# A change to a kernel

A Trainium2 kernel in Tile. Each change is traced through the code before it is run; then its result is given, and at the end why.

## The inputs

From the reference program:

~~~python
D_MODEL = 2048
BATCH = 1
SEQ = 256
DEPTH = 1
BLK = 128
EPS = 1e-6
NEG = -1e30
TINY = 1e-30
FORCE = 1e4
A_DILATIONS = (1, 4, 16)
A_WINDOWS = (128, 512, 2048)
A_GROUPS = 3
A_HEADS = 4
A_HD = 128
B_HEADS = 16
B_KV = 2
B_REP = B_HEADS // B_KV
B_HD = 64
CMP_LEN = 32
CMP_STRIDE = 16
CMP_HIDDEN = 128
SLC_LEN = 64
N_SEL = 16
WIN = 512
N_BRANCH = 2
X_HEADS = 4
X_HD = 128
N_MEM = 256
PEER_HEADS = 8
PEER_DK = 256
N_KEYS = 128
N_EXPERTS = N_KEYS * N_KEYS
PEER_TOPK = 16
PEER_V_SCALE = 0.25
A_QKV_COLS = 3 * A_GROUPS * A_HEADS * A_HD
B_Q_COLS = B_HEADS * B_HD
B_KV_COLS = 3 * 2 * B_KV * B_HD
B_GATE_COLS = B_HEADS * 3
MERGE_COLS = N_BRANCH * D_MODEL
IN_COLS = A_QKV_COLS + B_Q_COLS + B_KV_COLS + B_GATE_COLS + MERGE_COLS
SPLITS = [A_QKV_COLS, A_QKV_COLS + B_Q_COLS, A_QKV_COLS + B_Q_COLS + B_KV_COLS, A_QKV_COLS + B_Q_COLS + B_KV_COLS + B_GATE_COLS]
kernel_name = 'hybrid_dilated_nsa_peer_block'
_drawn_inputs = setup_inputs
def setup_inputs(seed: int = 0) -> dict:
    key = jax.random.key(seed)
    ks = jax.random.split(key, 25)
    L, D = DEPTH, D_MODEL
    def nrm(k, shape, scale):
        return jax.random.normal(k, shape, jnp.float32) * scale
    def gain(k, shape):
        return 1.0 + 0.01 * jax.random.normal(k, shape, jnp.float32)
    return {
        'x': nrm(ks[0], (BATCH, SEQ, D), 1.0),
        'mem': nrm(ks[1], (BATCH, N_MEM, D), 1.0),
        'norm_mix': gain(ks[2], (L, D)),
        'w_in': nrm(ks[3], (L, D, IN_COLS), D ** -0.5),
        'w_cmp_k1': nrm(ks[4], (L, CMP_LEN * B_HD, CMP_HIDDEN), (CMP_LEN * B_HD) ** -0.5),
        'w_cmp_k2': nrm(ks[5], (L, CMP_HIDDEN, B_HD), CMP_HIDDEN ** -0.5),
        'pe_cmp_k': nrm(ks[6], (L, CMP_LEN, B_HD), 0.1),
        'w_cmp_v1': nrm(ks[7], (L, CMP_LEN * B_HD, CMP_HIDDEN), (CMP_LEN * B_HD) ** -0.5),
        'w_cmp_v2': nrm(ks[8], (L, CMP_HIDDEN, B_HD), CMP_HIDDEN ** -0.5),
        'pe_cmp_v': nrm(ks[9], (L, CMP_LEN, B_HD), 0.1),
        'w_up_a': nrm(ks[10], (L, A_HEADS * A_HD, D), (A_HEADS * A_HD) ** -0.5),
        'w_up_b': nrm(ks[11], (L, B_HEADS * B_HD, D), (B_HEADS * B_HD) ** -0.5),
        'w_out': nrm(ks[12], (L, D, D), D ** -0.5),
        'norm_x': gain(ks[13], (L, D)),
        'norm_mem': gain(ks[14], (L, D)),
        'w_xq': nrm(ks[15], (L, D, X_HEADS * X_HD), D ** -0.5),
        'w_xkv': nrm(ks[16], (L, D, 2 * X_HEADS * X_HD), D ** -0.5),
        'w_xo': nrm(ks[17], (L, X_HEADS * X_HD, D), (X_HEADS * X_HD) ** -0.5),
        'norm_ffn': gain(ks[18], (L, D)),
        'w_pq': nrm(ks[19], (L, D, PEER_HEADS * PEER_DK), D ** -0.5),
        'sub_keys1': nrm(ks[20], (L, N_KEYS, PEER_DK // 2), (PEER_DK // 2) ** -0.5),
        'sub_keys2': nrm(ks[21], (L, N_KEYS, PEER_DK // 2), (PEER_DK // 2) ** -0.5),
        'expert_u': nrm(ks[22], (L, N_EXPERTS, D), D ** -0.5),
        'expert_v': nrm(ks[23], (L, N_EXPERTS, D), PEER_V_SCALE),
        'norm_final': gain(ks[24], (D,)),
    }
def setup_inputs(seed=0):
    import zlib
    import numpy as np
    out = dict(_drawn_inputs(seed))
    spreads = {}
    factors = {'norm_mix': 5.828,
     'pe_cmp_k': 8.0,
     'norm_x': 8.0,
     'norm_mem': 8.0,
     'norm_ffn': 34.336,
     'norm_final': 32.179}
    for name, (base, spread) in spreads.items():
        noise = np.random.default_rng([zlib.crc32(name.encode()), seed]).standard_normal(out[name].shape)
        drawn = base * np.exp(spread * noise) if base else spread * noise
        out[name] = __import__('jax').numpy.asarray(drawn.astype(out[name].dtype))
    for name, factor in factors.items():
        out[name] = (out[name] * factor).astype(out[name].dtype)
    return out
~~~

## The kernel

This version passes the check below. Parts that the changes do not touch are left out, as marked.

~~~python
from contextlib import ExitStack, contextmanager
import numpy as np
import concourse.bacc as _bacc
import concourse.bass as bass
import concourse.tile as tile
from concourse import mybir
from concourse.bass_utils import run_bass_kernel_spmd
F32 = mybir.dt.float32
R = mybir.dt.float32r
U32 = mybir.dt.uint32
AF = mybir.ActivationFunctionType
ALU = mybir.AluOpType
AX = mybir.AxisListType
PSUM = bass.MemoryType.PSUM
D = 2048
T = 256
KT = D // 128
EPS = 1e-6
NEG = -1e30
TINY = 1e-30
DIL = (1, 4, 16)
XSCALE = 128.0 ** -0.5
BSCALE = 0.125
# ... lines 24 to 34 stand in the diff
class Banks:
    def __init__(self, pool, tags):
        self.pool, self.tags, self.n = pool, tags, 0
    def tile(self, shape, dt, name):
        self.n += 1
        return self.pool.tile(shape, dt, name=name, tag=self.tags[(self.n - 1) % len(self.tags)])
def drain(gen):
    for _ in gen:
        pass
def setup(tc, I, out):
    c = Ctx()
    c.tc, c.nc, c.I, c.out = tc, tc.nc, I, out
    nc = c.nc
    c.guards = []
    def pool(name, bufs=1, space=None, side=None):
        kw = {}
        if space is not None:
            kw["space"] = space
        if side is not None:
            kw["side"] = side
        g = tc.tile_pool(name=name, bufs=bufs, **kw)
# ... lines 56 to 58 left out
    c.g_raw, c.rawp = pool("raw", 3)
    c.g_hl, c.hlp = pool("hl", 4)
    c.g_rp, c.rp = pool("rp")
    c.g_pp, c.pp = pool("ps", 1, PSUM)
    c.pj = Banks(c.pp, ["b0", "b1", "b2", "b3"])
    c.rfree = [f"rp{i}" for i in range(8)]
    c.bg = []
    c.n_tick, c.rate = 0, 1
    c.ident = c.cp.tile([128, 128], F32, name="ident")
    nc.gpsimd.dma_start(c.ident[:], I["cst"][:, 0:128])
    c.gains = c.cp.tile([128, 4, KT], F32, name="gains")
    nc.scalar.dma_start(c.gains[:], I["gains"])
    c.iota = c.cp.tile([128, 128], F32, name="iota")
    nc.gpsimd.dma_start(c.iota[:], I["cst"][:, 128:256])
# ... lines 73 to 75 left out
def rpage(c, shape, name):
    tag = c.rfree.pop(0)
    t = c.rp.tile(shape, R, name=name, tag=tag)
    return t, tag
def tick(c):
    c.n_tick += c.rate
    if c.n_tick < 1:
        return
    c.n_tick -= 1
    for g in list(c.bg):
        try:
            with c.tc.issue_after(c.last_sub):
                next(g)
            return
        except StopIteration:
            c.bg.remove(g)
def pipeline(items):
    depth = max(len(i) for i in items)
    for t in range(len(items) + depth - 1):
        for s in reversed(range(depth)):
            i = t - s
            if 0 <= i < len(items) and s < len(items[i]):
                items[i][s]()
        yield
def finish_bg(c):
    while c.bg:
        drain(c.bg.pop(0))
def split_unit(c, src, cols=512, raw=None, hl=None):
    nc = c.nc
    if raw is None:
        raw = c.rawp.tile([128, 2, 512], F32, name="raw", tag="raw")
    nc.sync.dma_start(raw[:, :, :cols], src)
    res = []
    for k in range(2):
# ... lines 110 to 114 left out
        nc.scalar.copy(h[:, :cols], raw[:, k, :cols])
        c.last_sub = nc.vector.tensor_sub(l[:, :cols], raw[:, k, :cols], h[:, :cols].bitcast(F32)).ins
        res.append((h, l))
    return res
def proj_tok(c, unit, nk, X, evac, cols=512):
    nc = c.nc
    ps = [c.pj.tile([128, 512], F32, name="pj") for _ in range(2)]
    for u in range(nk // 2):
        parts = split_unit(c, unit(u), cols)
        for k in range(2):
            kt = 2 * u + k
            h, l = parts[k]
            xh, xl = X(kt)
            for hf in range(2):
                s = slice(hf * 128, hf * 128 + 128)
# ... lines 130 to 133 left out
        tick(c)
    for hf in range(2):
        evac(hf, ps[hf])
def first_x(c, X):
    c.xz = c.cp.tile([128, 512], R, name="xz")
    c.nc.scalar.copy(c.xz[:, 0:256], X(0)[0].bitcast(F32))
    c.nc.scalar.activation(c.xz[:, 256:512], c.ident[:, 0:1].to_broadcast([128, 256]), AF.Copy, scale=0.0)
def proj_col(c, unit, nk, X, evac, step, pre=None):
    nc = c.nc
    ps = [c.pj.tile([128, 2, 256], F32, name="pj") for _ in range(2)]
    for u in range(nk // 2):
        if pre is not None:
            pre(u)
        parts = split_unit(c, unit(u))
        for k in range(2):
            kt = 2 * u + k
            h, l = parts[k]
            xh, xl = X(kt)
            for j in range(4):
                s = slice(j * 128, j * 128 + 128)
# ... lines 154 to 164 left out
def sumsq(c, ss, hf, nb, x, tmp):
    nc = c.nc
    if hf == 0:
        nc.scalar.activation(tmp[:, 0, :], x, AF.Square, accum_out=ss[:, hf, nb:nb + 1])
    else:
        nc.vector.scalar_tensor_tensor(tmp[:, 1, :], x, 1.0, x, ALU.mult, ALU.mult,
                                       accum_out=ss[:, hf, nb:nb + 1])
def rstd_of(c, ss, name):
    nc = c.nc
    ms = c.cp.tile([128, 2], F32, name=name + "_ms", tag="ms", bufs=2)
    rs = c.cp.tile([128, 2], F32, name=name + "_rs", tag="rs", bufs=2)
    nc.vector.reduce_sum(ms[:], ss[:], axis=AX.X)
    nc.vector.tensor_scalar(ms[:], ms[:], 1.0 / D, EPS, ALU.mult, ALU.add)
    nc.gpsimd.tensor_tensor(rs[:], ms[:], c.mhalf[:], op=ALU.pow)
    return rs
def rstd_row(c, rs, psp, pstag, name):
    nc = c.nc
    ps = psp.tile([128, 512], F32, name=pstag)
    for hf in range(2):
        nc.tensor.matmul(ps[:, hf * 128:hf * 128 + 128], rs[:, hf:hf + 1].to_broadcast([128, 128]), c.ident[:],
                         start=True, stop=True)
    row = c.cp.tile([128, 256], F32, name=name, tag="rsrow", bufs=2)
    nc.scalar.copy(row[:], ps[:, 0:256])
    return row
@contextmanager
def tc_after(c, insts):
    with ExitStack() as st:
        for i in insts:
            st.enter_context(c.tc.issue_after(i))
        yield
def new_ss(c, name):
    return c.cp.tile([128, 2, 4], F32, name=name, tag="ss", bufs=2)
def gain_T(c, src, dst, gi, nb, psp, pstag, qs=(0, 1)):
    nc = c.nc
    for q in qs:
        ps = psp.tile([128, 2, 256], F32, name=pstag)
        for k in range(2):
            o = (q * 2 + k) * 128
            for hf in range(2):
                nc.tensor.transpose(ps[:, k, hf * 128:hf * 128 + 128], src(hf)[:, o:o + 128], c.ident[:])
# ... lines 205 to 214 left out
def phase1(c):
    nc, I, pool = c.nc, c.I, c.pool
    c.g_p1, p1 = pool("p1")
    c.g_pr, pr = pool("pr", side="right")
    free = [(p1, f"pg{i}") for i in range(21)] + [(pr, f"pr{i}") for i in range(8)]
    def page(shape, name, dt=F32):
        p, tag = free.pop(0)
        return p.tile(shape, dt, name=name, tag=tag), (p, tag)
    scp, trp, pvp = Banks(c.pp, ["s0", "s1"]), Banks(c.pp, ["tr"]), Banks(c.pp, ["pv"])
    cst = I["cst"]
    tmp, tmp_s = page([128, 2, 512], "sqtmp")
    xs = [page([128, 2, 512], f"x{nb}") for nb in range(4)]
    for nb in range(4):
        for hf in range(2):
# ... lines 229 to 231 left out
    N = lambda kt: (nT[kt // 4][0][0][:, kt % 4, :], nT[kt // 4][1][0][:, kt % 4, :])
    xsrc = lambda hf, nb: xs[nb][0][:, hf, :]
    ss = new_ss(c, "ss0")
    for nb in range(4):
        last = gain_T(c, lambda hf, nb=nb: xsrc(hf, nb), N, 0, nb, c.pj, "pj")
    with tc_after(c, last):
        for nb in range(4):
# ... lines 239 to 243 left out
    tk = lambda: tick(c)
# ... lines 245 to 248 left out
    free.extend(s for _, s in xs)
# ... lines 250 to 270 left out
        for _ in range(6):
            yield
        for nb in range(4):
# ... lines 274 to 281 left out
        for nb in range(4):
# ... lines 283 to 300 left out
    free.extend(s for _, s in mem)
    attA, attB = pool("att", 2, side="right")
    ya = [page([128, 4, 256], "yah", R), page([128, 4, 256], "yal", R)]
    def item_a(hf, h, sh):
# ... lines 305 to 309 left out
        def scores():
            banks = [scp.tile([128, 2, 256], F32, name="sc") for _ in range(2)]
            sc = [banks[g // 2][:, g % 2, :nk] for g in range(3)]
            for g in range(3):
                nc.tensor.matmul(sc[g], aq[g][0][:, h, q0:q0 + 128], ak[g][0][:, h, 0:nk],
                                 start=True, stop=True)
            S = v["S"] = attB.tile([128, 4, 256], F32, name="S")
            st = v["st"] = attB.tile([128, 8], F32, name="st", bufs=4)
            for g in range(3):
                nc.vector.scalar_tensor_tensor(S[:, g, :nk], dmask[:, g, c0:], -A_SLOPES[g * 4 + h] / XSCALE,
                                               sc[g], ALU.mult, ALU.add)
            nc.vector.reduce_max(st[:, 0:1], S[:, 0:3, :nk], axis=AX.XY)
            nc.vector.tensor_scalar_mul(st[:, 1:2], st[:, 0:1], -XSCALE)
# ... lines 323 to 327 left out
        def flip():
            PT = v["PT"] = attB.tile([128, 8, 128], F32, name="PT")
            for i0 in range(0, len(pairs), 4):
                grp = pairs[i0:i0 + 4]
                tr = trp.tile([128, 4, 128], F32, name="tr")
# ... lines 333 to 335 left out
        def values():
            if h == 0:
                sh["pv"] = pvp.tile([128, 4, 128], F32, name="pv")
                sh["O"] = attB.tile([128, 4, 128], F32, name="O", bufs=1)
            pv = sh["pv"]
# ... lines 341 to 344 left out
        def out_t():
            tr = trp.tile([128, 4, 128], F32, name="tr")
# ... lines 347 to 352 left out
        for hf in range(2):
# ... lines 354 to 356 left out
        free.extend(s for _, s in aq + ak + av)
        yield
    c.bg.append(attn_a())
    c.rate = 0.5
# ... lines 361 to 376 left out
    def compress():
# ... lines 378 to 387 left out
        for which in range(2):
            w2s.append(attB.tile([128, 128], F32, name="w2"))
            nc.gpsimd.dma_start(w2s[-1][:], I["w2"][which])
            pes.append(attB.tile([128, 16], F32, name="pe"))
            nc.gpsimd.dma_start(pes[-1][:], I["pe"][which])
        yield
        for which in range(2):
            w1 = w1s[which]
            ps = trp.tile([128, 512], F32, name="tr")
            nc.tensor.matmul(ps[:, 0:256], perm[:], kvT[:, which, :], start=True, stop=True)
            X, X_s = page([128, 16, 32], "X")
# ... lines 399 to 410 left out
            hp = pvp.tile([128, 512], F32, name="pv")
# ... lines 412 to 436 left out
    def item_c(hf, sh):
        q0 = hf * 128
        v = {}
        def scores():
            cs = trp.tile([128, 16, 16], F32, name="tr")
            for r in range(8):
                nc.tensor.matmul(cs[:, 2 * r:2 * r + 2, :].rearrange("p a b -> p (a b)"),
                                 bq[r // 4][0][:, r % 4, q0:q0 + 128], kc[:], start=True, stop=True)
            Sc = v["Sc"] = attB.tile([128, 16, 16], F32, name="Sc", bufs=1)
            st = v["st"] = attB.tile([128, 2, 16], F32, name="cst16")
            nc.vector.scalar_tensor_tensor(Sc[:].rearrange("p a b -> p (a b)"), cs[:].rearrange("p a b -> p (a b)"),
                                           BSCALE, cmask[:, 128 + hf * 256:384 + hf * 256], ALU.mult, ALU.add)
            nc.vector.reduce_max(st[:, 0, :], Sc[:], axis=AX.X)
            nc.vector.tensor_sub(Sc[:], Sc[:], st[:, 0, :][:, :, None].to_broadcast([128, 16, 16]))
# ... lines 451 to 463 left out
            ct = trp.tile([128, 2, 128], F32, name="tr")
# ... lines 465 to 469 left out
    def item_b(hf, r, sh):
# ... lines 471 to 475 left out
        def scores():
            sc = [scp.tile([128, 2, 256], F32, name="sc") for _ in range(2)]
            for g in range(2):
                p = slice(g * 64, g * 64 + 64)
                for br in range(2):
                    nc.tensor.matmul(sc[g][:, br, :nk], bq[r // 4][0][p, r % 4, q0:q0 + 128],
                                     kvT[p, 2 + br, 0:nk], start=True, stop=True)
            S = v["S"] = attB.tile([128, 4, 256], F32, name="S")
            st = v["st"] = attB.tile([128, 4, 4], F32, name="stb")
            for g in range(2):
                nc.vector.scalar_tensor_tensor(
                    S[:, 2 * g:2 * g + 2, :nk], dmask[:, 3, c0:][:, None, :].to_broadcast([128, 2, nk]),
                    -B_SLOPES[g * 8 + r] / BSCALE, sc[g][:, :, :nk], ALU.mult, ALU.add)
            nc.vector.reduce_max(st[:, 0, :], S[:, :, :nk], axis=AX.X)
            nc.vector.tensor_scalar_mul(st[:, 1, :], st[:, 0, :], -BSCALE)
# ... lines 491 to 502 left out
        def flip():
            PT = v["PT"] = attB.tile([128, 8, 128], F32, name="PT")
            for i0 in range(0, len(pairs), 4):
                tr = trp.tile([128, 4, 128], F32, name="tr")
# ... lines 507 to 509 left out
        def values():
            if r % 4 == 0:
                sh["pv"] = pvp.tile([128, 4, 128], F32, name="pv")
            pv = sh["pv"]
# ... lines 514 to 526 left out
        c.rate = 0.5
        items = []
        for hf in range(2):
# ... lines 530 to 534 left out
    c.rate = 1
    mgen = {}
    for b in range(8):
        t = page([128, 2, 512], f"mg{b}")
        mg.append(t)
        def ev(hf, ps, t=t):
# ... lines 541 to 543 left out
    free.extend([s for _, s in bq] + [kvT_s, vtok_s, dmask_s, cmask_s])
# ... lines 545 to 550 left out
    xr = [page([128, 2, 512], f"xr{nb}") for nb in range(4)]
    for nb in range(4):
        nc.gpsimd.dma_start(xr[nb][0][:], I["x"][:, nb * 512:nb * 512 + 512].rearrange("(h p) f -> p h f", p=128))
# ... lines 554 to 561 left out
    def mix_T(nb):
        ga = mg[nb][0]
        for q in range(2):
            ps = trp.tile([128, 2, 256], F32, name="tr")
            for k in range(2):
                for hf in range(2):
                    o = (2 * q + k) * 128
                    nc.tensor.transpose(ps[:, k, hf * 128:hf * 128 + 128], ga[:, hf, o:o + 128], c.ident[:])
            split_ps(c, mx[nb][0][0][:, 2 * q:2 * q + 2, :], mx[nb][1][0][:, 2 * q:2 * q + 2, :], ps[:])
    for nb in range(4):
        ga, gb = mg[nb][0], mg[4 + nb][0]
        proj_tok(c, lambda u, b=nb: I["w_up_a"][b, u], 4, YA, gate_ev(ga))
        if nb:
            mix_T(nb - 1)
        proj_tok(c, lambda u, b=nb: I["w_up_b"][b, u], 8, YB, gate_ev(gb))
        for hf in range(2):
# ... lines 578 to 582 left out
    xk, xk_s = page([128, 4, 256], "xk")
    def last_mix():
        yield
        mix_T(3)
    c.rate = 1
    c.bg.append(last_mix())
    first_x(c, M)
    proj_col(c, lambda u: I["w_xkv"][0, u], KT, M, to_cols(xk, norm_m["row"]), tk)
    finish_bg(c)
    free.extend(s for _, s in mg + ya + yb)
    xv, xv_s = page([128, 2, 512], "xv")
    xq, xq_s = page([128, 4, 256], "xq")
    xn = [(page([128, 4, 256], f"xnh{i}", R), page([128, 4, 256], f"xnl{i}", R)) for i in range(4)]
# ... lines 596 to 599 left out
    for nb in range(4):
        proj_tok(c, lambda u, b=nb: I["w_out"][b, u], KT, MX, add_ev(xr[nb][0]))
        def x_T(nb=nb):
            gain_T(c, lambda hf: hsrc(hf, nb), XN, 1, nb, trp, "tr")
            if nb == 0:
                first_x(c, XN)
            for hf in range(2):
                sumsq(c, ssx, hf, nb, hsrc(hf, nb), tmp)
            if nb == 3:
                norm_x["rs"] = rstd_of(c, ssx, "nx")
                norm_x["row"] = rstd_row(c, norm_x["rs"], trp, "tr", "rowx")
# ... lines 611 to 614 left out
    def last_x():
        yield
        x_T()
    c.bg.append(last_x())
    xqp = []
    proj_col(c, lambda u: I["w_xq"][0, u], KT, XN, lambda i, ps: xqp.append(ps), tk)
# ... lines 621 to 626 left out
    for hf in range(2):
        q0 = hf * 128
        sc = [scp.tile([128, 2, 256], F32, name="sc") for _ in range(2)]
        for h in range(4):
            nc.tensor.matmul(sc[h // 2][:, h % 2, :], xq[:, h, q0:q0 + 128], xk[:, h, :], start=True, stop=True)
        S = attB.tile([128, 4, 256], F32, name="S")
        st = attB.tile([128, 4, 4], F32, name="stb")
        for i in range(2):
            nc.vector.reduce_max(st[:, 0, 2 * i:2 * i + 2], sc[i][:], axis=AX.X)
        nc.vector.tensor_scalar_mul(st[:, 1, :], st[:, 0, :], -XSCALE)
        for h in range(4):
            nc.scalar.activation(S[:, h, :], sc[h // 2][:, h % 2, :], AF.Exp, bias=st[:, 1, h:h + 1], scale=XSCALE,
                                 accum_out=st[:, 2, h:h + 1])
        nc.vector.reciprocal(st[:, 3, :], st[:, 2, :])
        xatt.append((S, st))
    proj_tok(c, lambda u: I["w_xkv"][1, u], KT, M, to_tok(xv, norm_m["rs"]))
    for hf in range(2):
# ... lines 644 to 646 left out
        for i0 in range(2):
            tr = trp.tile([128, 4, 128], F32, name="tr")
            for i in range(4):
                h, mt = 2 * i0 + i // 2, i % 2
                nc.tensor.transpose(tr[:, i, :], S[:, h, mt * 128:mt * 128 + 128], c.ident[:])
            (nc.scalar.copy if i0 else nc.vector.tensor_copy)(PT[:, 4 * i0:4 * i0 + 4, :], tr[:])
        pv = c.pj.tile([128, 4, 128], F32, name="pv")
        O = attB.tile([128, 4, 128], F32, name="O")
        for h in range(4):
            for mt in range(2):
                nc.tensor.matmul(pv[:, h, :], PT[:, 2 * h + mt, :], xv[:, mt, h * 128:h * 128 + 128],
                                 start=mt == 0, stop=mt == 1)
            if h % 2:
                nc.scalar.activation(O[:, h, :], pv[:, h, :], AF.Copy, scale=st[:, 3, h:h + 1])
            else:
                nc.vector.tensor_scalar_mul(O[:, h, :], pv[:, h, :], st[:, 3, h:h + 1])
        xatt[hf] = O
    for hf in range(2):
        q0 = hf * 128
        tr = Banks(c.pp, [("tr", "pv")[hf]]).tile([128, 4, 128], F32, name="tr")
        for h in range(4):
            nc.tensor.transpose(tr[:, h, :], xatt[hf][:, h, :], c.ident[:])
        split_ps(c, xo[0][0][:, :, q0:q0 + 128], xo[1][0][:, :, q0:q0 + 128], tr[:])
# ... lines 670 to 674 left out
    def f_T(nb):
        gain_T(c, lambda hf: hsrc(hf, nb), c.FN, 3, nb, trp, "tr")
        if nb == 0:
            first_x(c, c.FN)
        for hf in range(2):
            sumsq(c, ssf, hf, nb, hsrc(hf, nb), tmp)
        nc.sync.dma_start(c.h3[:, nb * 512:nb * 512 + 512].rearrange("(h p) f -> p h f", p=128), xr[nb][0][:])
    def last_f():
        yield
        f_T(3)
        c.rsf = rstd_of(c, ssf, "nf")
        c.rowf = rstd_row(c, c.rsf, trp, "tr", "rowf")
    for nb in range(4):
        proj_tok(c, lambda u, b=nb: I["w_xo"][b, u], 4, XO, add_ev(xr[nb][0]))
        if nb < 3:
            f_T(nb)
    c.rfree += [xo[0][1], xo[1][1]]
    fT += [rpage(c, [128, 2, 2, 256], f"f{i}") for i in (6, 7)]
    c.bg.append(last_f())
    c.pq0 = []
    proj_col(c, lambda u: I["w_pq"][0, u], KT, c.FN, lambda i, ps: c.pq0.append(ps), tk)
    finish_bg(c)
    attX.__exit__(None, None, None)
    for g in (c.g_p1, c.g_pr):
        g.__exit__(None, None, None)
def phase2(c):
    nc, I, pool = c.nc, c.I, c.pool
    g_s2, sp = pool("s2")
    g_ga, gap = pool("ga")
    g_w, wp = pool("wt")
# ... lines 705 to 711 stand in the diff
    selm = sp.tile([128, SELW], F32, name="selm")
    nc.gpsimd.dma_start(selm[:], I["sel"])
    grp = []
    o = 0
    for gi, (t0, n, k) in enumerate(GROUPS):
        cc = 128 // k
        grp.append({"t0": t0, "n": n, "k": k, "cc": cc, "mask": selm[:, o:o + k], "sum": selm[:, o + k:o + k + 128],
                    "idx": sp.tile([128, cc], U32, name=f"idx{gi}"), "gate": sp.tile([128, cc], F32, name=f"gate{gi}"),
                    "a": sp.tile([128, cc], F32, name=f"a{gi}"), "rs": sp.tile([128, 1], F32, name=f"rs{gi}")})
        o += k + 128
    identr = qp.tile([128, 128], R, name="identr")
    nc.scalar.copy(identr[:], c.ident[:])
    sk = qp.tile([128, 2, 128], F32, name="sk")
    nc.gpsimd.dma_start(sk[:], I["sub_keys"])
    rep = qp.tile([128, len(GROUPS), 128], F32, name="rep")
    nc.gpsimd.dma_start(rep[:], I["rep"])
    for gi, g in enumerate(grp):
        g["rep"] = rep[:, gi, :]
    v = qp.tile([128, 2, 16, 16], F32, name="v")
    ix = qp.tile([128, 2, 16, 16], U32, name="ix")
# ... lines 732 to 818 stand in the diff
            nc.tensor.transpose(ps[:], ef[:, i, :], c.ident[:])
            nc.scalar.copy(eT[i][:, hf * 128:hf * 128 + na], ps[:, 0:na])
        yield
    def paced(ins):
        c.tc.add_manual_dep(ins.ins, c.last_sub.name, SYNC, reason="pace")
    def rows(g):
        x = g["x"] = gap.tile([128, D], F32, name="gx", tag="gx", bufs=2)
        gn = gap.tile([128, D], F32, name="ga", tag="ga", bufs=GA)
        for k in range(g["k"]):
            paced(nc.gpsimd.dma_start(x[k * g["n"]:(k + 1) * g["n"], :], c.h3[g["t0"]:g["t0"] + g["n"], :]))
        paced(nc.gpsimd.dma_start(gn[:], I["norm_ffn"].to_broadcast([128, D])))
        return lambda: nc.vector.scalar_tensor_tensor(x[:], x[:], g["rs"][:], gn[:], ALU.mult, ALU.mult)
    def fetch(g, i, table, use):
        t = gap.tile([128, D], F32, name="ga", tag="ga", bufs=GA)
        paced(nc.gpsimd.indirect_dma_start(out=t[:], out_offset=None, in_=table,
                                           in_offset=bass.IndirectOffsetOnAxis(ap=g["idx"][:, i:i + 1], axis=0)))
        return lambda: use(g, i, t)
    def dot(g, i, t):
        nc.vector.scalar_tensor_tensor(t[:], t[:], 1.0, g["x"][:], ALU.mult, ALU.mult, accum_out=g["a"][:, i:i + 1])
        if i == g["cc"] - 1:
            nc.scalar.activation(g["a"][:], g["a"][:], AF.Gelu_apprx_tanh)
            nc.vector.tensor_mul(g["a"][:], g["a"][:], g["gate"][:])
    def add(g, i, t):
        if i == 0:
            if g is grp[0]:
                g["acc"] = gap.tile([128, D], F32, name="acc", tag="gx", bufs=2)[:]
            else:
                o = 6144 + D * (grp.index(g) - 1)
                g["acc"] = flat[:, o:o + D]
            nc.vector.tensor_scalar_mul(g["acc"], t[:], g["a"][:, 0:1])
        else:
            nc.vector.scalar_tensor_tensor(g["acc"], t[:], g["a"][:, i:i + 1], g["acc"], ALU.mult, ALU.add)
    steps = []
    for g in grp:
        steps.append(lambda g=g: rows(g))
# ... lines 854 to 859 stand in the diff
            wait.append(st())
            if len(wait) == GA:
                wait.pop(0)()
            yield
        for w in wait:
            w()
    gq = []
    def gtick():
        state["unit"] = state.get("unit", 0) + 1
        if not gq:
            return
        if "rate" not in state:
            state["rate"] = len(steps) / (504 - state["unit"])
            state["g"] = 0.0
        state["g"] += state["rate"]
        while state["g"] >= 1 and gq:
            state["g"] -= 1
            drainstep()
    def drainstep():
        try:
            next(gq[0])
        except StopIteration:
            gq.pop(0)
    def spread():
# ... lines 884 to 893 stand in the diff
                oh2 = sp.tile([128, 128], F32, name="oh2", bufs=6)
                nc.vector.tensor_scalar(oh1[:], c.iota[:], eT[0][:, n:n + 1], None, ALU.is_equal)
                nc.vector.tensor_scalar(oh2[:], c.iota[:], eT[1][:, n:n + 1], eT[2][:, n:n + 1],
                                        ALU.is_equal, ALU.mult)
                nc.tensor.matmul(gp[:, j, :], oh1[:], oh2[:], start=True, stop=True)
            gv = gp[:].rearrange("p n e -> p e n")
            ns = slice(n0, n0 + 4)
            Ea, Eb = min(state["E"], NE1), max(state["E"] - NE1, 0)
            if Ea:
                nc.vector.tensor_mul(wta[:, :Ea, ns], wta[:, :Ea, ns], gv[:, :Ea, :])
            if Ea < NE1:
                nc.scalar.copy(wta[:, Ea:, ns], gv[:, Ea:NE1, :])
            if Eb:
                nc.vector.tensor_mul(wtb[:, :Eb, ns], wtb[:, :Eb, ns], gv[:, NE1:NE1 + Eb, :])
            if Eb < 128 - NE1:
                nc.scalar.copy(wtb[:, Eb:, ns], gv[:, NE1 + Eb:, :])
# ... lines 910 to 917 stand in the diff
        if b:
            res = []
            proj_col(c, lambda u, b=b: I["w_pq"][b, u], KT, c.FN, lambda i, ps: res.append(ps), tk)
        for i in range(2):
# ... lines 922 to 937 stand in the diff
                ps = skp.tile([128, 3, NA], F32, name="sc")
                for k in range(n):
                    for i in range(2):
                        nc.tensor.matmul(ps[:, k, :], identr[:], c.FN(k0 + k)[i][:, 0:NA], start=i == 0 and k == 0,
# ... lines 942 to 953 stand in the diff
        t = p.tile([128, 2, 512], F32, name="raw", tag=tag)
        nc.sync.dma_start(t[:], src)
        return t
    c.rate = 2
    for b in range(32):
# ... lines 959 to 965 stand in the diff
                if b == 0:
                    nc.scalar.copy(x, wta[:, kt, :])
                    x = wta[:, kt, :]
                for j in range(4):
                    c.last_sub = nc.tensor.matmul(ps[j][:, 0:NA], raw[:, k, j * 128:j * 128 + 128], x,
                                                  start=kt == 0, stop=kt == KT - 1).ins
            for _ in range(2 if c.rate > 1 else 1):
                tick(c)
            gtick()
        while e0 >= NE1 and state["wtb"] is None:
            tick(c)
        Nd = state["N"]
        for j in range(4):
            e = e0 + j
            wt = wta[:, e, :] if e < NE1 else state["wtb"][:, e - NE1, :]
            if Nd:
                gl = sp.tile([128, NA], F32, name="gl", bufs=3)
                nc.scalar.activation(gl[:, :Nd], ps[j][:, :Nd], AF.Gelu_apprx_tanh)
                nc.vector.tensor_mul(wt[:, :Nd], wt[:, :Nd], gl[:, :Nd])
            if Nd < NA:
                nc.scalar.activation(wt[:, Nd:], ps[j][:, Nd:NA], AF.Gelu_apprx_tanh)
# ... lines 987 to 997 stand in the diff
        c.last_sub = nc.tensor.matmul(o, raw[:, d // 4 % 2, d % 4 * 128:d % 4 * 128 + 128], wt,
                                      start=e == 0 and d % 3 == 0, stop=e == 127, skip_group_check=True).ins
    kept = {}
    for e in range(128):
        for u in range(2):
            raw = load(I["v"][e, u])
            for d in range(8 * u, 8 * u + 8):
                if e < 126:
                    mm(e, d, raw)
                else:
                    kept[e, d] = raw
            gtick()
        if e == 44:
            for nb in range(4):
                nc.gpsimd.dma_start(hres[nb], c.h3[:, nb * 512:nb * 512 + 512].rearrange("(h p) f -> p h f", p=128))
            for i in range(2):
                nc.gpsimd.dma_start(gb[i], I["norm_final"][:, i * 1024:i * 1024 + 1024].to_broadcast([128, 1024])
                                    .rearrange("p (a b) -> p a b", a=2))
    while gq:
        drainstep()
    ysb = [c.hlp.tile([128, 512], F32, name="ysb", tag="wh") for i in range(4)]
    ysb += [c.hlp.tile([128, 512], F32, name="ysb", tag="wl") for i in range(2)]
    sq = c.rawp.tile([128, 2, 512], F32, name="sq", tag="raw")
    fin = c.cp.tile([128, 2, 8], F32, name="fin")
    ss, rs = [fin[:, hf, 0:4] for hf in range(2)], [fin[:, hf, 5:6] for hf in range(2)]
    n1 = NA - 128
    def close(i):
        ds = range(3 * i, min(3 * i + 3, KT))
        for d in ds:
            for e in (126, 127):
                mm(e, d, kept[e, d])
        w = len(ds) * NA
        (nc.scalar.copy if i % 2 else nc.vector.tensor_copy)(ysb[i][:, 0:w], yt[i][:, 0:w])
    def turn(nb):
        zt = (spare, tags[0:2], tags[2:4], spare)[nb]
        z = [c.pp.tile([128, 512], F32, name=f"z{h}", tag=zt[h]) for h in range(2)]
# ... lines 1034 to 1048 stand in the diff
        nc.vector.reduce_sum(ms, ss[hf], axis=AX.X)
        nc.vector.tensor_scalar(ms, ms, 1.0 / D, EPS, ALU.mult, ALU.add)
        nc.gpsimd.tensor_tensor(rs[hf], ms, c.mhalf[:, 0:1], op=ALU.pow)
    def norm(hf, nb):
        x = hres[nb][:, hf, :]
        if nb == 0:
            nc.scalar.activation(x, x, AF.Copy, scale=rs[hf])
            nc.gpsimd.tensor_mul(x, x, gb[0][:, 0, :])
        else:
            nc.vector.scalar_tensor_tensor(x, x, rs[hf], gb[nb // 2][:, nb % 2, :], ALU.mult, ALU.mult)
    def store(hf, nb):
        nc.sync.dma_start(c.out[0, hf * 128:hf * 128 + 128, nb * 512:nb * 512 + 512], hres[nb][:, hf, :])
    close(0)
    close(1)
    turn(0)
    close(2)
    turn(1)
    close(3)
# ... lines 1067 to 1070 left out
    for hf in range(2):
        stat(hf)
    for hf in range(2):
        for nb in (0, 1, 2, 3):
            norm(hf, nb)
    for hf in range(2):
        for nb in (1, 2, 3, 0):
            store(hf, nb)
    for g in (g_w, g_ga, g_s2, state["g2"]):
        g.__exit__(None, None, None)
def build(tc, I, out):
    c = setup(tc, I, out)
# ... lines 1083 to 1088 left out
def units(w, nb, cols=512):
    k = w.shape[0]
    return np.ascontiguousarray(w.reshape(k // 256, 2, 128, nb, cols).transpose(3, 0, 2, 1, 4))
def constants():
# ... lines 1093 to 1098 left out
    for i, dil in enumerate(DIL):
# ... lines 1100 to 1102 left out
    for hf in range(2):
# ... lines 1104 to 1112 left out
def selections():
    row, cols = np.arange(128), []
    for t0, n, k in GROUPS:
        cols.append((row[:, None] // n) == np.arange(k)[None, :])
        cols.append((row[:, None] % n) + t0 - 128 == row[None, :])
    rep = [row[:, None] == t0 - 128 + row[None, :] % n for t0, n, _ in GROUPS]
    return np.concatenate(cols, 1).astype(np.float32), np.stack(rep, 1).astype(np.float32)
def pack(inp):
# ... lines 1121 to 1151 left out
    a["sel"], a["rep"] = selections()
    a["norm_final"] = np.ascontiguousarray(f("norm_final")[None, :])
    return a
def kernel(**inputs):
    nc = _bacc.Bacc("TRN2", target_bir_lowering=False, num_devices=1)
    arrays = pack(inputs)
    I = {k: nc.dram_tensor(f"in_{k}_dram", v.shape, mybir.dt.from_np(v.dtype), kind="ExternalInput").ap()
         for k, v in arrays.items()}
    out = nc.dram_tensor("out_0_dram", [1, T, D], F32, kind="ExternalOutput").ap()
    with tile.TileContext(nc) as tc:
        build(tc, I, out)
    r = run_bass_kernel_spmd(nc, [{f"in_{k}_dram": v for k, v in arrays.items()}], core_ids=[0])
    return r.results[0]["out_0_dram"]
~~~

## The check

Each version is built for the chip and then run in the instruction-level simulator with its race detector on. The run must end, and the outputs must be finite and agree with the reference within bounds. A version can fail by a data race, a semaphore race, a deadlock, NaN or inf, wrong values, a read of memory that it has not written, or a refusal by the build. The simulator fills memory that was never written with NaN and refuses most reads of bytes that still belong to an earlier tile. Tile gives a tile its slot at its first write; tiles of one tag take their slots in the order in which the code first writes them, while other ready work may be reordered; a deadlock over slots is found when the kernel is built.

## Change 1, to the kernel above

~~~diff
--- before.py
+++ after.py
@@ -24,11 +24,13 @@
 A_SLOPES = [float(np.float32(2.0 ** (-8.0 * (i + 1) / 12))) for i in range(12)]
 B_SLOPES = [float(np.float32(2.0 ** (-8.0 * (i + 1) / 16))) for i in range(16)]
 ROW_NAMES = ("norm_mix", "norm_x", "norm_mem", "norm_ffn")
-NA = 168
-GROUPS = ((192, 64, 2), (176, 16, 8), (168, 8, 16))
+NA = 160
+GROUPS = ((192, 64, 2), (160, 32, 4))
 SELW = sum(k + 128 for _, _, k in GROUPS)
-NE1 = 79
+NE1 = 76
+NPF = 7
 GA = 3
+LAG = 6
 SYNC = mybir.DependencyInfo(mybir.DependencyClass.Sync, mybir.DependencyReason.DATA)
 class Ctx:
     pass
@@ -705,7 +707,7 @@
     wta = wp.tile([128, NE1, NA], F32, name="wta")
     flat = wta[:].rearrange("p e n -> p (e n)")
     g_q, qp = pool("rt", side="right")
-    skp, gpp = Banks(c.pp, ["s0", "s1"]), Banks(c.pp, ["tr", "pv"])
+    skp = Banks(c.pp, ["s0", "s1"])
     up = Banks(c.pp, ["b0", "b1", "b2", "b3", "tr", "pv"])
     eT = [sp.tile([128, NA], F32, name=f"eT{i}") for i in range(3)]
     state = {"E": 0, "N": 0, "wtb": None}
@@ -732,87 +734,83 @@
     ixf = qp.tile([128, 2, 16, 16], F32, name="ixf")
     vs = qp.tile([128, 2, 8, 16], F32, name="vs")
     ci = qp.tile([128, 2, 8, 16], U32, name="ci")
+    cands = {}
     def top16(vals, idx, src, tmp):
         nc.vector.max(vals[:, 0:8], src)
         nc.vector.max_index(idx[:, 0:8], vals[:, 0:8], src)
         nc.vector.match_replace(tmp, vals[:, 0:8], src, -3.0e38)
         nc.vector.max(vals[:, 8:16], tmp)
         nc.vector.max_index(idx[:, 8:16], vals[:, 8:16], tmp)
-    def route_keys(b, sb):
-        for hf in (1, 0):
-            for j in range(4):
-                a = 4 * b + j
-                tmp = qp.tile([128, 256], F32, name="tmp", bufs=2)
-                top16(v[:, hf, a, :], ix[:, hf, a, :], sb[:, hf, j, :], tmp[:, 0:128])
-                yield
-    def route_sums(hf):
-        def item(h):
-            w = {}
-            def sums():
-                w["c"] = qp.tile([128, 16, 16], F32, name="cand", bufs=2)
-                nc.gpsimd.tensor_tensor(w["c"][:], v[:, hf, 2 * h, :][:, :, None].to_broadcast([128, 16, 16]),
+    efs = [qp.tile([128, 4, 128], F32, name=f"ef{hf}") for hf in range(2)]
+    def route(b, hf, sb):
+        for j in range(4):
+            a = 4 * b + j
+            tmp = qp.tile([128, 256], F32, name="tmp", bufs=2)
+            top16(v[:, hf, a, :], ix[:, hf, a, :], sb[:, j, :], tmp[:, 0:128])
+            if j % 2:
+                h = a // 2
+                cand = qp.tile([128, 16, 16], F32, name=f"cand{hf}", bufs=2)
+                nc.gpsimd.tensor_tensor(cand[:], v[:, hf, 2 * h, :][:, :, None].to_broadcast([128, 16, 16]),
                                         v[:, hf, 2 * h + 1, :][:, None, :].to_broadcast([128, 16, 16]), op=ALU.add)
-            def best():
-                tmp = qp.tile([128, 256], F32, name="tmp", bufs=2)
-                top16(vs[:, hf, h, :], ci[:, hf, h, :], w["c"][:].rearrange("p a b -> p (a b)"), tmp[:])
-            return [sums, best]
-        yield from pipeline([item(h) for h in range(8)])
+                cands[h, hf] = cand
+            yield
+        nc.vector.tensor_copy(ixf[:, hf, 4 * b:4 * b + 4, :], ix[:, hf, 4 * b:4 * b + 4, :])
+        for h in (2 * b, 2 * b + 1):
+            tmp = qp.tile([128, 256], F32, name="tmp", bufs=2)
+            top16(vs[:, hf, h, :], ci[:, hf, h, :], cands.pop((h, hf))[:].rearrange("p a b -> p (a b)"), tmp[:])
+            yield
+        cif = ci[:, hf, 2 * b:2 * b + 2, :].rearrange("p b c -> p (b c)")
+        for s in range(2):
+            iu = qp.tile([128, 32], U32, name="iu", bufs=2)
+            fl = qp.tile([128, 32], F32, name="fl", bufs=2)
+            if s == 0:
+                nc.vector.tensor_single_scalar(iu[:], cif, 4, op=ALU.logical_shift_right)
+            else:
+                nc.vector.tensor_single_scalar(iu[:], cif, 15, op=ALU.bitwise_and)
+            nc.vector.tensor_copy(fl[:], iu[:])
+            eq = qp.tile([128, 32, 16], F32, name="eq", bufs=2)
+            nc.vector.tensor_tensor(eq[:], fl[:][:, :, None].to_broadcast([128, 32, 16]),
+                                    c.iota[:, 0:16][:, None, :].to_broadcast([128, 32, 16]), op=ALU.is_equal)
+            for k in range(2):
+                h = 2 * b + k
+                nc.vector.tensor_tensor(eq[:, 16 * k:16 * k + 16, :], eq[:, 16 * k:16 * k + 16, :],
+                                        ixf[:, hf, 2 * h + s, :][:, None, :].to_broadcast([128, 16, 16]), op=ALU.mult)
+            nc.vector.reduce_sum(efs[hf][:, s, b * 32:b * 32 + 32], eq[:], axis=AX.X)
+            yield
     def assign(hf):
-        nc.vector.tensor_copy(ixf[:, hf].rearrange("p b c -> p (b c)"), ix[:, hf].rearrange("p b c -> p (b c)"))
-        ef = qp.tile([128, 4, 128], F32, name="ef", bufs=1)
+        ef = efs[hf]
         gs = qp.tile([128, 2, 8], F32, name="gs")
         g3 = ef[:, 2, :].rearrange("p (a c) -> p a c", c=16)
         v3 = vs[:, hf, :, :]
         nc.vector.tensor_sub(g3, v3, v3[:, :, 0:1].to_broadcast([128, 8, 16]))
         nc.scalar.activation(g3, g3, AF.Exp)
+        if hf == 1:
+            nc.vector.scalar_tensor_tensor(ef[:, 3, :], ef[:, 0, :], 128.0, ef[:, 1, :], ALU.mult, ALU.add)
         yield
         nc.vector.reduce_sum(gs[:, 0, :], g3, axis=AX.X)
         nc.vector.reciprocal(gs[:, 1, :], gs[:, 0, :])
         nc.vector.tensor_mul(g3, g3, gs[:, 1, :][:, :, None].to_broadcast([128, 8, 16]))
-        fl = []
-        for s in range(2):
-            iu = qp.tile([128, 128], U32, name="iu")
-            fl.append(qp.tile([128, 128], F32, name=f"fl{s}"))
-            cif = ci[:, hf].rearrange("p b c -> p (b c)")
-            if s == 0:
-                nc.vector.tensor_single_scalar(iu[:], cif, 4, op=ALU.logical_shift_right)
-            else:
-                nc.vector.tensor_single_scalar(iu[:], cif, 15, op=ALU.bitwise_and)
-            nc.vector.tensor_copy(fl[s][:], iu[:])
-        yield
-        for s in range(2):
-            for h4 in range(4):
-                eq = qp.tile([128, 32, 16], F32, name="eq", bufs=2)
-                nc.vector.tensor_tensor(eq[:], fl[s][:, h4 * 32:h4 * 32 + 32][:, :, None].to_broadcast([128, 32, 16]),
-                                        c.iota[:, 0:16][:, None, :].to_broadcast([128, 32, 16]), op=ALU.is_equal)
-                for k in range(2):
-                    h = 2 * h4 + k
-                    nc.vector.tensor_tensor(eq[:, 16 * k:16 * k + 16, :], eq[:, 16 * k:16 * k + 16, :],
-                                            ixf[:, hf, 2 * h + s, :][:, None, :].to_broadcast([128, 16, 16]), op=ALU.mult)
-                nc.vector.reduce_sum(ef[:, s, h4 * 32:h4 * 32 + 32], eq[:], axis=AX.X)
-                yield
-        if hf == 1:
-            nc.vector.scalar_tensor_tensor(ef[:, 3, :], ef[:, 0, :], 128.0, ef[:, 1, :], ALU.mult, ALU.add)
-            for g in grp:
-                k, cc = g["k"], g["cc"]
-                pr = skp.tile([128, 1], F32, name="sc")
-                nc.tensor.matmul(pr[:], g["rep"], c.rsf[:, 1:2], start=True, stop=True)
-                nc.scalar.copy(g["rs"][:], pr[:])
-                ps = skp.tile([128, 2, 128], F32, name="sc")
-                nc.tensor.matmul(ps[:].rearrange("p a b -> p (a b)"),
-                                 g["rep"],
-                                 ef[:, 2:4, :].rearrange("p a b -> p (a b)"), start=True, stop=True)
-                for i in range(2):
-                    m = qp.tile([128, k, cc], F32, name="gm", bufs=1)
-                    nc.vector.tensor_tensor(m[:], ps[:, i, :].rearrange("p (k c) -> p k c", k=k),
-                                            g["mask"][:, :, None].to_broadcast([128, k, cc]), op=ALU.mult)
-                    if i == 0:
-                        nc.vector.reduce_sum(g["gate"][:], m[:].rearrange("p k c -> p c k"), axis=AX.X)
-                    else:
-                        r = qp.tile([128, cc], F32, name="gr", bufs=1)
-                        nc.vector.reduce_sum(r[:], m[:].rearrange("p k c -> p c k"), axis=AX.X)
-                        nc.vector.tensor_copy(g["idx"][:], r[:])
-                yield
+        for _ in range(LAG):
+            yield
+        for g in grp if hf == 1 else ():
+            k, cc = g["k"], g["cc"]
+            pr = skp.tile([128, 1], F32, name="sc")
+            nc.tensor.matmul(pr[:], g["rep"], c.rsf[:, 1:2], start=True, stop=True)
+            nc.scalar.copy(g["rs"][:], pr[:])
+            ps = skp.tile([128, 2, 128], F32, name="sc")
+            nc.tensor.matmul(ps[:].rearrange("p a b -> p (a b)"), g["rep"],
+                             ef[:, 2:4, :].rearrange("p a b -> p (a b)"), start=True, stop=True)
+            for i in range(2):
+                m = qp.tile([128, k, cc], F32, name="gm", bufs=1)
+                nc.vector.tensor_tensor(m[:], ps[:, i, :].rearrange("p (k c) -> p k c", k=k),
+                                        g["mask"][:, :, None].to_broadcast([128, k, cc]), op=ALU.mult)
+                if i == 0:
+                    nc.vector.reduce_sum(g["gate"][:], m[:].rearrange("p k c -> p c k"), axis=AX.X)
+                else:
+                    r = qp.tile([128, cc], F32, name="gr", bufs=1)
+                    nc.vector.reduce_sum(r[:], m[:].rearrange("p k c -> p c k"), axis=AX.X)
+                    nc.vector.tensor_copy(g["idx"][:], r[:])
+            yield
         na = min(128, NA - 128 * hf)
         for i in range(3):
             ps = skp.tile([128, 128], F32, name="sc")
@@ -854,6 +852,19 @@
         steps += [lambda g=g, i=i: fetch(g, i, I["ur"], dot) for i in range(g["cc"])]
     for g in grp:
         steps += [lambda g=g, i=i: fetch(g, i, I["vr"], add) for i in range(g["cc"])]
+    steps.insert(len(steps) - grp[1]["cc"] + 8, lambda: fold(grp[0]))
+    def fold(g):
+        for nb in range(4):
+            z = c.pp.tile([128, 512], F32, name="zf", tag=state["spare"][nb % 2])
+            r = share_sums(g, z, nb)
+            x = state["hres"][nb][r, 1, :]
+            nc.vector.tensor_add(x, x, z[r, :])
+        return lambda: None
+    def share_sums(g, z, nb):
+        r = slice(g["t0"] - 128, g["t0"] - 128 + g["n"])
+        nc.tensor.matmul(z[r, :], g["sum"][:, r], g["acc"][:, nb * 512:nb * 512 + 512], start=True, stop=True,
+                         skip_group_check=True)
+        return r
     def gathered():
         wait = []
         for st in steps:
@@ -884,10 +895,9 @@
         g_q.__exit__(None, None, None)
         state["g2"], wbp = pool("wtb", side="right")
         wtb = state["wtb"] = wbp.tile([128, 128 - NE1, NA], F32, name="wtb")
-        c.rate = 0.5
-        up.tags = ["b0", "b1", "b2", "b3", "s0", "s1"]
+        c.rate = (NA // 4 + 1) / (236 - state["unit"])
         for n0 in range(0, NA, 4):
-            gp = gpp.tile([128, 4, 128], F32, name="gp")
+            gp = skp.tile([128, 4, 128], F32, name="gp")
             for j in range(4):
                 n = n0 + j
                 oh1 = sp.tile([128, 128], F32, name="oh1", bufs=6)
@@ -910,8 +920,21 @@
             state["N"] = n0 + 4
             yield
     c.rate = 1
-    keys = []
-    tk = lambda: tick(c)
+    front = []
+    page = lambda o, n=1024: flat[:, 16 * NA + o:16 * NA + o + n]
+    pf = [page(1024 * i).rearrange("p (a b) -> p a b", a=2) for i in range(NPF)]
+    ahead = []
+    def tk():
+        state["pq"] = state.get("pq", 0) + 1
+        if state["pq"] % 3 == 0 and len(ahead) < NPF:
+            i = len(ahead)
+            nc.sync.dma_start(pf[i], I["u"][i // 8, i % 8])
+            ahead.append(pf[i])
+        tick(c)
+        tick(c)
+    def last():
+        yield from assign(0)
+        yield from spread()
     for b in range(4):
         qt = qp.tile([128, 4, 256], F32, name="qt", bufs=1)
         res = c.pq0
@@ -922,16 +945,24 @@
             nc.vector.tensor_mul(qt[:, 2 * i:2 * i + 2, :], res[i][:],
                                  c.rowf[:, None, :].to_broadcast([128, 2, 256]))
         def scores(b=b, qt=qt):
-            sb = qp.tile([128, 2, 4, 128], F32, name="sb", bufs=2)
-            for hf in range(2):
+            sb = [page(1024 * NPF + 512 * b, 512).rearrange("p (a b) -> p a b", a=4),
+                  qp.tile([128, 4, 128], F32, name="sb", bufs=2)]
+            for hf in (1, 0):
                 ps = skp.tile([128, 4, 128], F32, name="sc")
                 for j in range(4):
                     nc.tensor.matmul(ps[:, j, :], qt[:, j, hf * 128:hf * 128 + 128], sk[:, j % 2, :],
                                      start=True, stop=True)
-                nc.scalar.copy(sb[:, hf, :, :], ps[:])
+                nc.scalar.copy(sb[hf][:], ps[:])
+            c.bg.append(route(b, 0, sb[0]))
+            if b == 3:
+                c.bg.append(last())
             yield
-            yield from route_keys(b, sb)
-        c.bg.append(scores())
+            yield from route(b, 1, sb[1][:])
+            if b == 3:
+                yield from assign(1)
+                gq.append(gathered())
+        front.append(scores())
+        c.bg.insert(sum(g in front for g in c.bg), front[-1])
         if b == 0:
             for k0 in range(0, KT, 3):
                 n = min(3, KT - k0)
@@ -942,12 +973,8 @@
                                          stop=i == 1, skip_group_check=True)
                 nc.vector.tensor_mul(wta[:, k0:k0 + n, :], ps[:, 0:n, :],
                                      c.rowf[:, None, 0:NA].to_broadcast([128, n, NA]))
-    def begin():
-        gq.append(gathered())
-        yield
-    c.bg += [route_sums(1), assign(1), begin(), route_sums(0), assign(0), spread()]
     xr = [c.rp.tile([128, 6, NA], F32, name=f"xr{i}", tag=f"rp{i}") for i in range(3)]
-    raws = Banks(None, [(c.rawp, "raw")] * 3 + [(c.rp, f"rp{i}") for i in range(3, 8)])
+    raws = Banks(None, [(c.rawp, "raw")] * 3 + [(c.rp, f"rp{i}") for i in range(3, 8)] + [(sp, "rawx")])
     def load(src):
         raws.n += 1
         p, tag = raws.tags[(raws.n - 1) % len(raws.tags)]
@@ -959,7 +986,8 @@
         e0 = 4 * b
         ps = [up.tile([128, 512], F32, name="up") for _ in range(4)]
         for u in range(8):
-            raw = load(I["u"][b, u])
+            i = 8 * b + u
+            raw = ahead[i] if i < len(ahead) else load(I["u"][b, u])
             for k in range(2):
                 kt = 2 * u + k
                 x = xr[kt // 6][:, kt % 6, :]
@@ -987,11 +1015,12 @@
         state["E"] = e0 + 4
     finish_bg(c)
     order = [up.tags[(up.n + i) % 6] for i in range(6)]
-    tags, spare = ["tr", "pv"] + order[:4], order[4:]
+    tags, spare = ["s0", "s1"] + order[:4], order[4:]
     yt = [c.pp.tile([128, 512], F32, name=f"y_{t}", tag=t) for t in tags]
     wpage = lambda i: flat[:, i * 1024:i * 1024 + 1024].rearrange("p (a b) -> p a b", a=2)
     hres = [wpage(i) for i in range(4)]
     gb = [wpage(4 + i) for i in range(2)]
+    state["spare"], state["hres"] = spare, hres
     def mm(e, d, raw):
         wt = wta[:, e, :] if e < NE1 else state["wtb"][:, e - NE1, :]
         o = yt[d // 3][:, d % 3 * NA:d % 3 * NA + NA]
@@ -1034,15 +1063,14 @@
         y = [ysb[d // 3][:, d % 3 * NA:d % 3 * NA + NA] for d in range(4 * nb, 4 * nb + 4)]
         for i in range(4):
             nc.tensor.transpose(z[0][:, i * 128:i * 128 + 128], y[i][:, 0:128], c.ident[:])
-        for j, g in enumerate(grp):
-            nc.tensor.matmul(z[1][:], g["sum"], g["acc"][:, nb * 512:nb * 512 + 512], start=j == 0,
-                             stop=j == len(grp) - 1, skip_group_check=True)
-            for i in range(4 if j == 0 else 0):
-                nc.tensor.matmul(z[1][0:n1, i * 128:i * 128 + 128], y[i][:, 128:NA], c.ident[:],
-                                 start=False, stop=False, skip_group_check=True)
+        for i in range(4):
+            nc.tensor.matmul(z[1][0:n1, i * 128:i * 128 + 128], y[i][:, 128:NA], c.ident[:], start=i == 0, stop=True,
+                             skip_group_check=True)
+        share_sums(grp[1], z[1], nb)
         for hf in range(2):
             x = hres[nb][:, hf, :]
-            nc.vector.tensor_add(x, x, z[hf][:])
+            n = 128 if hf == 0 else GROUPS[0][0] - 128
+            nc.vector.tensor_add(x[0:n], x[0:n], z[hf][0:n, :])
             nc.scalar.activation(sq[:, hf, :], x, AF.Square, accum_out=ss[hf][:, nb:nb + 1])
     def stat(hf):
         ms = fin[:, hf, 4:5]
~~~

### Trace

1. Hunks in order.
 - Constants: NA 168→160, two groups (192,64,2) and (160,32,4), NE1 79→76, new NPF=7 and LAG=6.
 - `gpp` goes; `skp` (s0, s1) serves it, and `up` keeps six tags.
 - Routing: `route(b, hf, sb)` replaces three stages; `efs`, `cand0/1`, `iu`, `fl`, `eq` change shape; `assign` shrinks.
 - `fold` and `share_sums` are new and write spare PSUM banks and `hres`.
 - `spread` takes banks from `skp` and a new rate.
 - `tk` prefetches into `pf` pages of `flat`; half of `sb` also lies in `flat`; the background order changes.
 - `raws` gains `(sp, "rawx")`, and seven loads are skipped.
 - `yt` moves to s0, s1 plus four; `turn` uses partition slices.

2. Tokens and groups. Dense tokens are 0..159, grp[1] covers 160..191 and grp[0] 192..255. k·n is 128 in both, so cc is 64 and 32. SELW = 130 + 132 = 262, and `selections` builds exactly that. `ps` of `[128, 3, NA]` is 480 floats, within one bank. For hf=1, na = 32, so eT fills columns 0..159.

3. Space. wta: 76·160·4 = 48640 bytes against 53088, so −4448. rawx adds 4096; selm falls by 592; eT and gl shrink slightly; idx/gate/a grow 96. wtb is 52·160·4 = 33280 against 32928, +352. In `rt`: ef +2048, cand +2048, sb −4096, iu and fl −1024, rep −512, so −1536. Neither phase grows.

4. Pages inside `flat` (12160 floats). `page` starts at 16·160 = 2560, just past the x data of kt 0..15. `pf[6]` ends at 2560+7168 = 9728. The last `sb` page ends at 9728+4·512 = 11776 < 12160. No page overlaps another.

5. Can wta writes destroy `pf` before it is read? Units 0..6 are all in b=0. `wt` writes reach e=16 (float 2560) only at b=4. `spread` writes `wta[:, Ea:, ns]`, so it must not start in b=0. After the last `c.bg.insert`, still ahead are scores(3) with one step, route eight and assign(1) ten (1+6+2+1), then route(3,0) eight and assign(0) eight: about 35 steps at two per unit. Spread cannot start before about unit 17, hence b≥2. Both `pf` and the x rows are consumed by then.

6. Can wta writes hit `sb[0]` pages early? They lie at e≥60, written by the up loop at b=15. Spread is behind every `route(b, 0)` in list order, because `last()` is appended after `route(3, 0)`. The number of `step` calls in `proj_col` is left out; even with no progress during projections, all 86 or so steps take 43 units, well below unit 120.

7. Order of generators. `tick` runs the first live generator of the list; `insert(sum(g in front ...))` puts a front after older fronts and before every back. assign(1) therefore ends before `last()` proceeds, and `g_q.__exit__` comes after all uses of `qp`. `gathered` uses only `sp`, `gap`, `flat` and PSUM. For `qt` with one buffer, scores(b) must read before qt(b+1) is written. Two ticks per `tk` over eight double units give 16 steps against nine per front; that call count is unseen, though `NPF` prefetches at every third call fit 24 calls.

8. Routing values. `ixf` is copied for 4b..4b+3 before `eq` reads `2*h+s` with h = 2b+k, which is 4b+2k+s. `efs` columns b·32..b·32+31 are heads 2b and 2b+1. cand keeps two live tiles per hf and has two buffers per hf, so interleaved halves do not block each other. `ef[:, 3]` is built before the group matmuls. tmp, iu, fl and eq live inside one step.

9. Gather schedule. Steps: 1+64+1+32+64+32 plus fold = 195. gq opens near unit 10, so the rate is about 195/494 = 0.395. grp[1]'s first add is step 162 and runs two steps later, near unit 425, e≈84. Its acc is floats 6144..8191, e 38..51, already consumed. Had gq opened later, the point would only be later.

10. Does fold run before its inputs exist? It is inserted at index 194−32+8 = 170; the last grp[0] add (step 161) is executed by step 163. Step 170 falls near unit 442, while `hres` is loaded at e=44, unit about 345, and `state["spare"]` is set at 256. The `gx` tag is first written as x0, x1, acc: acc takes x0's slot after its last dot. Fold is ordered through its tiles.

11. Is the fold matmul legal? `z[r, :]` is partitions 64..127 with 64 stationary columns, and for grp[1] 32..63 with 32. The Trainium skill's TensorE page lets an output start at 0/32/64/96, that start being the column tile. Each `start=True` clears only its own quadrants per the PSUM page. DVE reads only `z[r, :]`, with one PSUM input and matching quadrant starts.

12. `turn`: four matmuls into `z[1][0:32]`, `start=i == 0`. The first clears quadrant 0 of the bank; later column blocks find clear bits and overwrite. share_sums writes quadrant 1, all 512 columns. Then n = 192−128 = 64 rows are added, all written; rows 64..127 were folded earlier. Every token receives its share exactly once.

13. PSUM tags. After `finish_bg`, s0 and s1 hold finished gp tiles, so yt may take them; order[:4] and spare are the six `up` tags. Eight banks, no sharing. turn(1) and turn(2) take the banks of yt[0..1] and yt[2..3], closed before by the printed calls up to close(3); the last calls are left out.

14. Could `sq` deadlock? It takes a `raw` slot while kept weights wait for later `close` calls. Loads: 249+256 = 505, over nine entries. The last four have indices 6, 7, 8, 0: rp6, rp7, rawx and one `raw`. The other two raw slots hold loads 497 and 498, which belong to e=123 and e=124 and are read in the loop. Of three raw buffers only one is kept, so `sq` finds a free slot before close(2).

15. Rate. rate 2 leaves a surplus in `n_tick`, so spread finishes sooner than planned. The branches on `state["E"]` and `state["N"]` handle any interleaving: gates are copied for e≥E and multiplied for e<E.

16. No place leads to a failure. The riskiest accesses are the `pf` and `sb` pages inside wta, closed by the order in `c.bg` and by `load` being skipped only for i<7; then the kept `raw` slot of step 14, closed by the count of three. Residual doubt lies in the unseen `step` calls and the build's acceptance of the offset outputs. The forecast is a pass.

Verdict before the run: it passes the check (chance of passing: 85 in 100).

### Result

The version passed the check.

## Why change 1 passed

A near version deadlocked:

~~~text
DeadlockException: Deadlock detected!
Tile gp_10644 (needed by I-10649, InstMatmult from kernel.py::909) is waiting for a slot of tag 'pv' of pool 'ps' (bufs=1); all of that tag's slots are held by up_10560.
Tile gl_10826 (needed by I-10827, InstActivation from kernel.py::1012) is waiting for a slot of tag 'gl' (without tag= or offset=, a tile's tag is its name) of pool 's2' (bufs=3); all of that tag's slots are held by gl_10814, gl_10818, gl_10822.
Tile raw_11487 (needed by I-11488, InstDMACopy from kernel.py::983) is waiting for a slot of tag 'rp7' of pool 'rp' (bufs=1); all of that tag's slots are held by raw_11146.
[cut]
~~~

From that version to this one:

~~~diff
--- before.py
+++ after.py
@@ -708,5 +708,5 @@
     flat = wta[:].rearrange("p e n -> p (e n)")
     g_q, qp = pool("rt", side="right")
-    skp, gpp = Banks(c.pp, ["s0", "s1"]), Banks(c.pp, ["tr", "pv"])
+    skp = Banks(c.pp, ["s0", "s1"])
     up = Banks(c.pp, ["b0", "b1", "b2", "b3", "tr", "pv"])
     eT = [sp.tile([128, NA], F32, name=f"eT{i}") for i in range(3)]
@@ -750,5 +750,5 @@
             if j % 2:
                 h = a // 2
-                cand = qp.tile([128, 16, 16], F32, name="cand", bufs=2)
+                cand = qp.tile([128, 16, 16], F32, name=f"cand{hf}", bufs=2)
                 nc.gpsimd.tensor_tensor(cand[:], v[:, hf, 2 * h, :][:, :, None].to_broadcast([128, 16, 16]),
                                         v[:, hf, 2 * h + 1, :][:, None, :].to_broadcast([128, 16, 16]), op=ALU.add)
@@ -897,7 +897,6 @@
         wtb = state["wtb"] = wbp.tile([128, 128 - NE1, NA], F32, name="wtb")
         c.rate = (NA // 4 + 1) / (236 - state["unit"])
-        up.tags = ["b0", "b1", "b2", "b3", "s0", "s1"]
         for n0 in range(0, NA, 4):
-            gp = gpp.tile([128, 4, 128], F32, name="gp")
+            gp = skp.tile([128, 4, 128], F32, name="gp")
             for j in range(4):
                 n = n0 + j
@@ -1017,5 +1016,5 @@
     finish_bg(c)
     order = [up.tags[(up.n + i) % 6] for i in range(6)]
-    tags, spare = ["tr", "pv"] + order[:4], order[4:]
+    tags, spare = ["s0", "s1"] + order[:4], order[4:]
     yt = [c.pp.tile([128, 512], F32, name=f"y_{t}", tag=t) for t in tags]
     wpage = lambda i: flat[:, i * 1024:i * 1024 + 1024].rearrange("p (a b) -> p a b", a=2)
~~~

The place most likely to break was PSUM slots while `spread` runs inside an up block. `spread` starts from `tick`, so `gp` is first written after that block's four `up` tiles are opened and before their Gelu reads.

In the near version `gp` took `tr`/`pv`. `up.tags = [...]` changed only later `up` tiles, so the open block kept `pv`. The message shows `gp_10644` waiting for `pv`, held by `up_10560`, and `gl_10826` waiting for three held `gl` slots. Likely `up_10560` is the block's fourth tile: the three `gl` tiles wait in `tensor_mul(wt[:, :Nd], ...)` for columns that `gp` fills, and the fourth Gelu, which would free `pv`, needs a fourth `gl`. That closes the cycle.

Here `gp = skp.tile(...)` uses s0/s1, which no `up` tile ever holds. Their earlier tenants are freed by routing reads, by the x-row `tensor_mul` into `wta` or, for an earlier `gp`, by the gate writes, which need at most Gelus of earlier blocks (e < E), so `gp` never waits for a Gelu of the open block. `tags` names s0/s1 to match.

The rule comes from the code and the message. The starting kernel has the same `gpp` and `up.tags` lines; it passes, so likely `spread` began there in a block where `pv` was not the fourth tile (not traced).

On a chip. No chip run of this version is shown, and a pass in the simulator leaves that open.

The trace in hindsight. Step 16 decided on the `pf`/`sb` pages and the kept `raw` slot; both closures recount correctly. The cycle through `gp`, `up` and `gl` was never traced: step 13 looks at s0/s1 only after `finish_bg`, and step 15 closes the values of the `E`/`N` branches, not slots.

Step 1 is false: "`eq` change shape"; it stays `[128, 32, 16]`, `bufs=2`, on both sides. `ef` and `cand` keep their shapes too, `[128, 4, 128]` and `[128, 16, 16]`; only their number doubles, and of the five names only `iu` and `fl` change shape.

Step 7 rests on `step` calls left out of `proj_col`, and step 13 in part on omitted closing calls. The run settles for the checker that the offset PSUM outputs build and that `qt` and `sq` do not deadlock.

To carry over. When background work that takes PSUM slots is interleaved into a block, check whether its tag can be held by a tile of the open block whose release needs a result of that same work, counting the small slots (here three `gl` for four Gelu results) in between.
